# A change to a kernel

A Trainium2 kernel in Tile for eight cores. Each change is traced through the code before it is run; then its result is given, and at the end why.

## The inputs

From the reference program:

~~~python
D_MODEL = 1024
BATCH = 1
SEQ = 128
DEPTH = 2
DEC_BATCH = 1
DEC_SEQ = 1024
PAST_LEN = 256
GRID_W = 64
N_MIXERS = 2
N_GLA_LAYERS = (DEPTH + N_MIXERS - 1) // N_MIXERS
N_FNET_LAYERS = DEPTH // N_MIXERS
GLA_HEADS = 4
GLA_QK = D_MODEL // 2
GLA_V = D_MODEL
GLA_DK = GLA_QK // GLA_HEADS
GLA_DV = GLA_V // GLA_HEADS
GATE_RANK = 16
GATE_TAU = 16.0
CHUNK = 64
GLA_IN = 2 * GLA_QK + 2 * GLA_V + 2 * GATE_RANK
FNET_GROUPS = 4
FNET_GW = D_MODEL // FNET_GROUPS
FFN_DIM = 2816
CONV_W = 3
EPS = 1e-6
kernel_name = "hybrid_gla_fnet_diffusion_step"
_drawn_inputs = setup_float32
def setup_float32(seed: int = 0) -> dict:
    key = jax.random.key(0)
    ks = jax.random.split(key, 24)
    f32 = jnp.float32
    nrm = lambda k, shape, s: jax.random.normal(k, shape, f32) * s
    D = D_MODEL
    return {
        'x_prompt': nrm(ks[0], (BATCH, SEQ, D), 1.0),
        'x_sample': nrm(ks[1], (DEC_BATCH, DEC_SEQ, D), 1.0),
        'state_gla': nrm(ks[2], (DEC_BATCH, N_GLA_LAYERS, 2, GLA_HEADS, GLA_DK, GLA_DV), 0.5),
        'c': nrm(ks[3], (DEC_BATCH, D), 1.0),
        'c_ctx': nrm(ks[4], (D,), 1.0),
        'norm_mix_g': 1.0 + nrm(ks[5], (DEPTH, D), 0.02),
        'norm_ffn_g': 1.0 + nrm(ks[6], (DEPTH, D), 0.02),
        'w_mod': nrm(ks[7], (DEPTH, D, 6 * D), 0.5 * D ** -0.5),
        'b_mod': nrm(ks[8], (DEPTH, 6 * D), 0.02),
        'gla_w_in': nrm(ks[9], (N_GLA_LAYERS, D, GLA_IN), D ** -0.5),
        'gla_w_g2': nrm(ks[10], (N_GLA_LAYERS, 2, GATE_RANK, GLA_QK), GATE_RANK ** -0.5),
        'gla_b_g': nrm(ks[11], (N_GLA_LAYERS, 2, GLA_QK), 0.1),
        'gla_norm_g': 1.0 + nrm(ks[12], (N_GLA_LAYERS, GLA_DV), 0.02),
        'gla_w_o': nrm(ks[13], (N_GLA_LAYERS, GLA_V, D), GLA_V ** -0.5),
        'fnet_w_in': nrm(ks[14], (N_FNET_LAYERS, D, D), D ** -0.5),
        'fnet_w_o': nrm(ks[15], (N_FNET_LAYERS, D, D), D ** -0.5),
        'ffn_w_up': nrm(ks[16], (DEPTH, D, 2 * FFN_DIM), D ** -0.5),
        'ffn_conv_w': nrm(ks[17], (DEPTH, CONV_W, FFN_DIM), CONV_W ** -0.5),
        'ffn_conv_b': nrm(ks[18], (DEPTH, FFN_DIM), 0.02),
        'ffn_w_down': nrm(ks[19], (DEPTH, FFN_DIM, D), FFN_DIM ** -0.5),
        'final_norm_g': 1.0 + nrm(ks[20], (D,), 0.02),
    }
def setup_float32(seed=0):
    import zlib
    import numpy as np
    out = dict(_drawn_inputs(seed))
    spreads = {}
    factors = {'state_gla': 8.0,
     'norm_ffn_g': 7.225,
     'gla_norm_g': 8.0,
     'ffn_conv_b': 8.0,
     'final_norm_g': 2.946}
    for name, (base, spread) in spreads.items():
        noise = np.random.default_rng([zlib.crc32(name.encode()), seed]).standard_normal(out[name].shape)
        drawn = base * np.exp(spread * noise) if base else spread * noise
        out[name] = __import__('jax').numpy.asarray(drawn.astype(out[name].dtype))
    for name, factor in factors.items():
        out[name] = (out[name] * factor).astype(out[name].dtype)
    return out
def setup_inputs():
    return {k: jnp.asarray(v).astype(jnp.bfloat16) for k, v in setup_float32(0).items()}
~~~

## The kernel

This version passes the check below. Parts that the changes do not touch are left out, as marked.

~~~python
import numpy as np
import ml_dtypes
from concourse import bass, mybir
BF = mybir.dt.bfloat16
F32 = mybir.dt.float32
OP = mybir.AluOpType
AF = mybir.ActivationFunctionType
AX = mybir.AxisListType
ALL = [list(range(8))]
C8 = ("core_a", "core_b", "hbm")
T = 144
FB = [(0, 128), (128, 128), (256, 96)]
def input_shard_spec():
    return {
        "x_prompt": (None, C8, None),
        "x_sample": (None, C8, None),
        "state_gla": (None, None, None, ("core_a", "core_b"), None, "hbm"),
        "c": (None, C8),
        "c_ctx": (C8,),
        "w_mod": (None, C8, None),
        "ffn_conv_w": (None, None, C8),
        "ffn_conv_b": (None, C8),
        "ffn_w_down": (None, C8, None),
    }
def _tables():
    p = np.arange(128)
    ident = np.eye(128)
    blk = (p[:, None] // 64) == (p[None, :] // 64)
    mf = (blk & (p[:, None] <= p[None, :])).astype(np.float64)
    mb = (blk & (p[:, None] >= p[None, :])).astype(np.float64)
    sf = ((p[:, None] <= np.arange(16)[None, :])).astype(np.float64)
    sb = ((p[:, None] >= np.arange(16)[None, :]) & (p[:, None] < 16)).astype(np.float64)
    ones = np.ones((128, 128))
    c = np.arange(256)
    ang = 2 * np.pi * ((c[:, None] * c[None, :]) % 256) / 256
    ccp = (np.cos(ang) / 16).reshape(2, 128, 256).transpose(1, 0, 2).reshape(128, 512)
    scp = (-np.sin(ang) / 16).reshape(2, 128, 256).transpose(1, 0, 2).reshape(128, 512)
    t = np.arange(128)
    a1 = 2 * np.pi * ((t[:, None] * t[None, :]) % 128) / 128
    cx = np.cos(a1) / np.sqrt(128)
    sx = np.sin(a1) / np.sqrt(128)
    small = np.concatenate([ident, ones, mf, mb, sf, sb, ccp, scp, cx, sx], axis=1)
    t = np.arange(512)
    m = np.arange(512)
    big = np.zeros((128, 4, 2, 2, 512))
    for par in range(2):
        a2 = 2 * np.pi * ((t[:, None] * (2 * m + par)[None, :]) % 1024) / 1024
        for cs, fn in enumerate((np.cos, np.sin)):
            big[:, :, par, cs, :] = (fn(a2) / 32).reshape(4, 128, 512).transpose(1, 0, 2)
    return small.astype(ml_dtypes.bfloat16), big.reshape(128, 8192).astype(ml_dtypes.bfloat16)
def kernel(tc, ins, outs):
    nc = tc.nc
    V, S, P, G = nc.vector, nc.scalar, nc.tensor, nc.gpsimd
    ET = mybir.EngineType
    small_np, big_np = _tables()
    small_d = nc.inline_tensor(small_np)
    big_d = nc.inline_tensor(big_np)
    pid = nc.partition_id()
    SYNC = mybir.DependencyInfo(mybir.DependencyClass.Sync, mybir.DependencyReason.DATA)
    with tc.sbuf_pool(name="sb", bufs=1) as sp, tc.psum_pool(name="ps", bufs=8) as pp, \
            tc.manual_schedule(engines={ET.PE, ET.Activation, ET.DVE, ET.SP}):
        def sb(shape, dt=BF, name=None, tag=None, bufs=1):
            return sp.tile(shape, dt, name=name, tag=tag or name, bufs=bufs)
        def ps(dt=F32):
            return pp.tile([128, 512 if dt == F32 else 1024], dt, name="ps", tag="ps")
        def ld(out, in_, eng=None, after=None):
            i = (eng or nc.sync).dma_start(out=out, in_=in_)
            if after is not None:
                tc.add_manual_dep(i.ins, after.ins.name, SYNC)
            return i
        chain = []
        st = {}
        def ldc(out, in_, n=3):
            i = ld(out, in_, after=chain[-n] if len(chain) >= n else None)
            chain.append(i)
            return i
        def coll(dst, src, pat, kind):
            with tc.collective(replica_groups=ALL, shared_outs=[dst], sems=1) as cc:
                (recv,) = cc.sems
                inc = cc.remote_dma_broadcast_einops(dst, src, remote_sem=recv, **{kind: pat})
                cc.wait_inc(recv, inc, acquire=[dst])
        def a2a(dst, src):
            coll(dst, src, "R p S f -> S p R f", "rearrange")
        def ag(dst, src):
            coll(dst, src, "R p f -> S p R f", "repeat")
        def warm(n):
            if n <= 0:
                return
            p = ps()
            for _ in range(n):
                P.matmul(p[:, 0:512], cst[:, 128:256], cst[:, 0:512], start=True, stop=True)
        def TT(o, a, b, op):
            return V.tensor_tensor(o, a, b, op)
        NLE = "natural_log_exp_and_others"
        SIL = "silu_and_others"
        cst = sb([128, small_np.shape[1]], BF, "cst")
        xl = sb([128, 1024], BF, "xl", tag="act", bufs=3)
        xc = sb([16, 1024], BF, "xc", tag="og")
        craw = sb([128, 2], BF, "craw")
        vrows = sb([128, 128], BF, "vrows")
        vrows2 = sb([10, 128], BF, "vrows2")
        cwr = sb([8, 352], BF, "cwr", tag="tmp")
        wm0 = sb([128, 6144], BF, "wm0")
        wqk = sb([128, 8, 1056], BF, "wqk")
        wv = sb([128, 8, 1024], BF, "wv")
        wr = sb([128, 8, 1024], BF, "wr")
        wo = sb([128, 8, 1024], BF, "wo")
# ... lines 108 to 111 left out
        V.memset(w2[:], 0.0)
        G1 = sb([128, 5632], BF, "G1", tag="wu")
        vct = sb([128, 1024], BF, "vct")
        ksct = G1[:, 3200:4224].rearrange("p (a t) -> p a t", a=8)
# ... lines 116 to 118 left out
        V.memset(ssq[:], 1.0)
        wiv = ins["gla_w_in"][0].rearrange("(k p) n -> p k n", p=128)
        wov = ins["gla_w_o"][0].rearrange("(k p) n -> p k n", p=128)
        ld(craw[:, 0:1], ins["c"][0].rearrange("(p a) -> p a", a=1), nc.scalar)
        S.preload_act_table_set(SIL)
        ld(craw[:, 1:2], ins["c_ctx"][:].rearrange("(p a) -> p a", a=1))
# ... lines 125 to 135 left out
        ident = cst[:, 0:128]
# ... lines 137 to 141 left out
        cxT = cst[:, 1568:1696]
        sxT = cst[:, 1696:1824]
# ... lines 144 to 146 left out
        MOD = sb([128, 96, 2], F32, "MOD")
        BM = sb([128, 128], F32, "BM")
        BM2 = sb([128, 64], F32, "BM2")
        mp = sb([128, 96, 2], F32, "mp")
        mall = sb([128, 8, 112], F32, "mall")
        def mods_part(b0, b1, w, cs):
            p = ps()
            for b in range(b0, b1):
                P.matmul(p[:, (b - b0) * 2:(b - b0) * 2 + 2], w[:, (b % 48) * 128 - cs:(b % 48) * 128 + 128 - cs], sc[:], start=True, stop=True)
            return V.tensor_copy(mp[:, b0:b1, :].rearrange("p a b -> p (a b)"), p[:, 0:(b1 - b0) * 2])
        def mods_ag(b0, b1):
            n = (b1 - b0) * 2
            ag(mall[:, :, 0:n], mp[:, b0:b1, :].rearrange("p a b -> p (a b)"))
        def mods_sum(b0, b1):
            n = (b1 - b0) * 2
            mv = MOD[:, b0:b1, :].rearrange("p a b -> p (a b)")
            V.tensor_reduce(mv, mall[:, :, 0:n].rearrange("p r f -> p f r"), AX.X, OP.add)
            TT(MOD[:, b0:b1, :], MOD[:, b0:b1, :], BM[:, b0:b1].unsqueeze(2).to_broadcast([128, b1 - b0, 2]), OP.add)
        ev = mods_part(0, 16, wm0, 0)
        mods_ag(0, 16)
        pt = ps(BF)
# ... lines 168 to 207 left out
        def rstd_of(sqv, w, out, n=1024.0):
            p = ps()
            for k in range(8):
                P.matmul(p[:, 0:w], ones, sqv[:, k, :], start=(k == 0), stop=(k == 7))
            S.activation(out, p[:, 0:w], AF.Ln, bias=epst[:], scale=1.0 / n)
            S.activation(out, out, AF.Exp, scale=-0.5)
        def gain(l, j, goff):
            g = sb([128, 8, 2], F32, f"G{l}{j}")
            b0 = l * 48 + (j + 1) * 8
            V.scalar_tensor_tensor(g[:], MOD[:, b0:b0 + 8, :], 1.0, BM[:, goff:goff + 8].unsqueeze(2).to_broadcast([128, 8, 2]), OP.add, OP.mult)
            b1 = l * 48 + j * 8
            return g, MOD[:, b1:b1 + 8, :]
        mods_sum(0, 16)
        g, bb = gain(0, 0, 96)
# ... lines 222 to 227 left out
        TT(hT[:, :, 128:144], hct[:], bb[:, :, 1:2].to_broadcast([128, 8, 16]), OP.add)
        def proj(w, c0, rhs, nb, evict, group=2, wd=T):
            for b in range(0, nb, group):
                p = ps()
                for i in range(group):
                    for k in range(8):
                        P.matmul(p[:, i * wd:(i + 1) * wd], w[:, k, c0 + (b + i) * 128:c0 + (b + i + 1) * 128], rhs(k), start=(k == 0), stop=(k == 7))
                evict(b, p)
# ... lines 236 to 243 left out
        PP = sb([128, 2, 4 * T + 1], F32, "PP", tag="u")
# ... lines 245 to 260 left out
        KS = G1[:, 1152:2176].rearrange("p (a t) -> p a t", a=8)
        kst = G1[:, 2176:3200].rearrange("p (a t) -> p a t", a=8)
        El = G1[:, 4224:5248].rearrange("p (a t) -> p a t", a=8)
        KSC = G1[:, 5248:5376].rearrange("p (a t) -> p a t", a=8)
# ... lines 265 to 273 left out
        EAB = sb([128, 4, 8, 128], BF, "EAB", tag="yrB")
        E1, E2, Ep, Em = EAB[:, 0], EAB[:, 1], EAB[:, 2], EAB[:, 3]
        Ec1 = sb([128, 8, 16], BF, "Ec1")
        Ec2 = sb([128, 8, 16], BF, "Ec2")
        Ecd = sb([128, 8, 16], BF, "Ecd")
        QS = sb([128, 8, 128], BF, "QS", tag="act", bufs=3)
        W3 = sb([128, 3072], BF, "W3", tag="wd")
        QD, KD, XL = (W3[:, i * 1024:(i + 1) * 1024].rearrange("p (a t) -> p a t", a=8) for i in range(3))
        QC = sb([128, 8, 16], BF, "QC")
        KDC = sb([128, 8, 16], BF, "KDC")
# ... lines 284 to 290 left out
        M_ = lambda o, a, b: TT(o, a, b, OP.mult)
        vt = sb([128, 1024], BF, "vt", tag="act", bufs=3)
        def vproj(b):
            p = ps()
            for i in range(2):
                for k in range(8):
                    P.matmul(p[:, i * T:(i + 1) * T], wv[:, k, (b + i) * 128:(b + i + 1) * 128], hT[:, k, :], start=(k == 0), stop=(k == 7))
            S.copy(f2(vT[:, b:2 + b, :]), p[:, 0:2 * T])
        def GD(z):
            zs, X, PS_, PI_ = zsl[z], (PIz if z == 0 else PSz)[z], PSz[z], PIz[z]
            GT = lambda o, a, b: G.tensor_tensor(o, a, b, OP.subtract)
            for i in range(2):
                GT(Dd[:, zs, 64 * i:64 * i + 64], X[:, :, 64 * i:64 * i + 64], bc(PI_[:, :, 64 * i + 31:64 * i + 32], 64))
            GT(Dl[:, zs, :], X[:, :, 0:128], bc(PI_[:, :, 63:64], 128))
            if z == 1:
                GT(D2[:, zs, :], X[:, :, 0:128], bc(PI_[:, :, 127:128], 128))
                GT(Dc2[:, zs, :], X[:, :, 128:144], bc(PI_[:, :, 143:144], 16))
            else:
                GT(D1[:, zs, :], X[:, :, 0:128], bc(PS_[:, :, 0:1], 128))
                GT(Dc1[:, zs, :], X[:, :, 128:144], bc(PS_[:, :, 128:129], 16))
# ... lines 311 to 341 left out
        pv = ps(BF)
# ... lines 343 to 386 left out
        RS = sb([128, 8, T], BF, "RS")
        proj(wr, 0, hk, 8, lambda b, p: rsb.append(p))
        S.activation(Ep, Dd, AF.Exp, scale=r16)
        S.activation(Em, Dd, AF.Exp, scale=-r16)
# ... lines 391 to 402 left out
        def chain_step(ch, c, eng=V):
            src, dst, u = (c, c + 1, c) if ch % 2 == 0 else (8 - c, 7 - c, 7 - c)
            eng.scalar_tensor_tensor(Sh[ch][:, dst, :], Sh[ch][:, src, :], dcv[ch // 2][:, u, ch % 2:ch % 2 + 1], (UrL, UrC)[ch // 2][:, u, (ch % 2) * 128:(ch % 2) * 128 + 128], OP.mult, OP.add)
        for hs, sgn in ((slice(0, 64), -r16), (slice(64, 128), r16)):
            S.activation(El[:, :, hs], Dl[:, :, hs], AF.Exp, scale=sgn)
        c0 = 0
# ... lines 409 to 431 left out
        def ctx_chain(c0, c1):
            for c in range(c0, c1):
                for ch in range(2, 4):
                    chain_step(ch, c)
            V.tensor_copy(SsC[:, c0:c1, 0:128], Sh[2][:, c0:c1, :])
            V.tensor_copy(SsC[:, 8 - c1:8 - c0, 128:256], Sh[3][:, 9 - c1:9 - c0, :])
        A = sb([128, 8, 128], BF, "A")
# ... lines 439 to 459 left out
        def ctx_prep():
            M_(QC[:, z0, :], qc, Ec1[:, z0, :])
            M_(QC[:, z1, :], qc, Ec2[:, z1, :])
            M_(KDC[:, z0, :], kc, Ecd[:, z0, :])
            M_(KDC[:, z1, :], kc, Ecd[:, z1, :])
        def ctx_qk():
            p = ps()
            for s in range(8):
                P.matmul(p[0:16, s * 16:(s + 1) * 16], KDC[:, s, :], QC[:, s, :], start=True, stop=True)
            for z in range(2):
                TT(Ac[0:16, 4 * z:4 * z + 4, :], p[0:16, 64 * z:64 * z + 64].rearrange("p (h t) -> p h t", h=4), mask16[z][0:16].unsqueeze(1).to_broadcast([16, 4, 16]), OP.mult)
        pt = ps(BF)
# ... lines 472 to 474 left out
        V.tensor_copy(BM2[:, 0:26], pt[:, 0:26])
        V.tensor_copy(BM2[0:96, 26:34], pt[0:96, 26:34])
        for b in range(2):
            V.tensor_scalar(RS[:, b:8:2, :], RS[:, b:8:2, :], BM2[:, 8 + b:9 + b], None, OP.mult)
        SaL, SaC = Sall[:, 0], Sall[:, 1]
        og = sb([128, 8, T], BF, "og")
        osq = W3[:, 0:1152].rearrange("p (a t) -> p a t", a=8)
        xg2 = sb([128, 8, T], F32, "xg2", tag="xg")
        HALF = ((0, 64), (64, 80), (64, 64), (128, 16))
        PARTS = (((0, 64, 0),), ((0, 64, 0), (64, 80, 1)), ((0, 64, 0),), ((0, 16, 1),))
        orstd = sb([128, 4, T], F32, "orstd")
        def o_mm(gr):
            c0, w = HALF[gr]
            p = ps()
            vv, AA, qq, ss, cc = (vct, Ac, QC, SaC, 0) if gr == 3 else (vt, A, QS, SaL, c0)
            for blk in range(8):
                h = blk // 2
                o = p[:, blk * w:(blk + 1) * w]
                for z in range(2):
                    P.matmul(o, vv[:, blk * 128:(blk + 1) * 128], AA[:, 4 * z + h, cc:cc + w], start=(z == 0), stop=False)
                for z in range(2):
                    P.matmul(o, ss[:, blk, z * 128:(z + 1) * 128], qq[:, 4 * z + h, cc:cc + w], start=False, stop=(z == 1))
            pv = p[:, 0:8 * w].rearrange("p (b t) -> p b t", b=8)
            return pv
        def o_sq(gr, pv):
            c0, w = HALF[gr]
            S.activation(osq[:, :, c0:c0 + w], pv, AF.Square)
        def o_norm(gr):
            c0, w = HALF[gr]
            p = ps()
            for h in range(4):
                for a in range(2):
                    P.matmul(p[:, h * w:(h + 1) * w], ones, osq[:, 2 * h + a, c0:c0 + w], start=(a == 0), stop=(a == 1))
            rv = orstd[:, :, c0:c0 + w]
            S.activation(rv, p[:, 0:4 * w].rearrange("p (h t) -> p h t", h=4), AF.Ln, bias=epst[:], scale=1.0 / 256)
            S.activation(rv, rv, AF.Exp, scale=-0.5)
        def o_mul(gr, pv):
            c0, w = HALF[gr]
            ot = sb([128, 8, 80], F32, "ot", tag="tmp")
            for a in range(2):
                TT(ot[:, a:8:2, 0:w], pv[:, a:8:2, :], orstd[:, :, c0:c0 + w], OP.mult)
            TT(og[:, :, c0:c0 + w], ot[:, :, 0:w], RS[:, :, c0:c0 + w], OP.mult)
        def gadd(hf, d0, nd, pv, l, j):
            c0, w = HALF[hf]
            tmp = sb([128, 8, 80], F32, "tmp")
            gt = MOD[:, l * 48 + j * 8 + d0:l * 48 + j * 8 + d0 + nd, :]
            for a, b, g in PARTS[hf]:
                TT(tmp[:, 0:nd, a:b], pv[:, :, a:b], gt[:, :, g:g + 1].to_broadcast([128, nd, b - a]), OP.mult)
            xv = xT[:, d0:d0 + nd, c0:c0 + w]
            st["ev"] = TT(xv, tmp[:, 0:nd, 0:w], xv, OP.add)
            S.activation(sq[:, d0:d0 + nd, c0:c0 + w], xv, AF.Square)
        def proj_half(hf, w_, src, evict):
            c0, w = HALF[hf]
            for d0 in (0, 4):
                nd = 4
                p = ps()
                for i in range(nd):
                    for k in range(8):
                        P.matmul(p[:, i * w:(i + 1) * w], w_[:, k, (d0 + i) * 128:(d0 + i + 1) * 128], src[:, k, c0:c0 + w] if src.shape[2] == T else src[:, k, :], start=(k == 0), stop=(k == 7))
                evict(d0, nd, p[:, 0:nd * w].rearrange("p (d t) -> p d t", d=nd))
        def norm_half(hf, gb, dst, w0=4, w1=0, mid=None):
            c0, w = HALF[hf]
            g, bb = gb
            xgv = xg2[:, :, c0:c0 + w]
            for a, b, q in PARTS[hf]:
                TT(xgv[:, :, a:b], xT[:, :, c0 + a:c0 + b], g[:, :, q:q + 1].to_broadcast([128, 8, b - a]), OP.mult)
            rs = sb([128, T], F32, "rstd", bufs=2)
            warm(w0)
            rstd_of(sq[:, :, c0:c0 + w], w, rs[:, 0:w])
            warm(w1)
            if mid:
                mid()
            TT(xgv, xgv, rs[:, 0:w].unsqueeze(1).to_broadcast([128, 8, w]), OP.mult)
            for a, b, q in PARTS[hf]:
                TT(dst[:, :, a:b], xgv[:, :, a:b], bb[:, :, q:q + 1].to_broadcast([128, 8, b - a]), OP.add)
        def hhalf(hf):
            return sb([128, 8, HALF[hf][1]], BF, f"h{'AB'[hf]}", tag=("vct", "hB")[hf])
        def ffn_in(hf, gb):
            hh = hhalf(hf)
            norm_half(hf, gb, hh)
            w = HALF[hf][1]
            H = sb([128, 8, 8 * w], BF, f"H{'AB'[hf]}", tag=f"H{'AB'[hf]}")
            ag(H[:], f2(hh[:]))
            return H[:].rearrange("p r (k t) -> p r k t", k=8)
        def load_up(l, after=None):
            wu = sb([128, 8, 2, 352], BF, f"wu{l}", tag="wu")
            src = ins["ffn_w_up"][l].rearrange("(k p) n -> p k n", p=128)
            ld(wu[:, :, 0, :], src[:, :, bass.ds(pid * 352, 352)], after=after)
            ld(wu[:, :, 1, :], src[:, :, bass.ds(pid * 352 + 2816, 352)])
            return wu
        def load_down(l):
            wd = sb([128, 3, 1024], BF, f"wd{l}", tag="wd")
            ld(wd[:, 0:2, :], ins["ffn_w_down"][l, 0:256].rearrange("(b p) n -> p b n", p=128))
            ld(wd[0:96, 2, :], ins["ffn_w_down"][l, 256:352, :])
            return wd
        wu0 = load_up(0, evq)
        h0 = sb([128, 1152], BF, "h0", tag="h")
        HB0 = sb([128, 5120], BF, "HB0", tag="HB")
        HA0 = sb([128, 4096], BF, "HA0", tag="HA")
        Hs = {0: HA0[:], 2: HB0[:, 0:4096], 3: HB0[:, 4096:5120]}
        hs = {0: h0[:, 0:512], 2: h0[:, 512:1024], 3: h0[:, 1024:1152]}
        Hk = {g: Hs[g].rearrange("p (r k t) -> p r k t", r=8, k=8) for g in Hs}
        hv = {g: hs[g].rearrange("p (k t) -> p k t", k=8) for g in hs}
        def ffn0_ag(g):
            ag(Hs[g].rearrange("p (r f) -> p r f", r=8), hs[g])
        pvA = o_mm(0)
        o_sq(0, pvA)
# ... lines 582 to 584 left out
        o_sq(2, pvB)
        warm(7)
        o_norm(2)
        warm(1)
        S.activation(Ec1[:, 0:4, :], Dc1[:, 0:4, :], AF.Exp, scale=r16)
        S.activation(Ec2[:, 4:8, :], Dc2[:, 4:8, :], AF.Exp, scale=-r16)
        S.activation(Ecd[:, 0:4, :], Dc1[:, 0:4, :], AF.Exp, scale=-r16)
        S.activation(Ecd[:, 4:8, :], Dc2[:, 4:8, :], AF.Exp, scale=r16)
        o_mul(0, pvA)
        mods_sum(16, 40)
        gb0 = gain(0, 3, 112)
        ga = lambda g: lambda d0, nd, pv: gadd(g, d0, nd, pv, 0, 2)
        proj_half(0, wo, og, ga(0))
        norm_half(0, gb0, hv[0], 0, 0, lambda: o_mul(2, pvB))
        ffn0_ag(0)
        V.memset(Sh[2][:, 0, :], 0.0)
        V.memset(Sh[3][:, 8, :], 0.0)
        ctx_chain(0, 2)
        proj_half(2, wo, og, ga(2))
        norm_half(2, gb0, hv[2], 7, 2, lambda: ctx_chain(2, 4))
        ffn0_ag(2)
        ctx_chain(4, 8)
        ctx_prep()
        a2a(Sall[:, 1], SsC)
        S.copy(fin[:, 0:128], Sh[2][:, 8, :])
        S.copy(fin[:, 128:256], Sh[3][:, 0, :])
        gate = []
        epst2 = ssq[:, 0:1]
        def cwb(l, b):
            n = FB[b][1]
            return [BM2[0:n, 10 + b * 8 + l * 3 + t:11 + b * 8 + l * 3 + t] for t in range(3)] + [BM2[0:n, 16 + b * 8 + l:17 + b * 8 + l]]
        def up_mm(wu, b, w, rhs, out):
            o, n = FB[b]
            for k in range(8):
                P.matmul(out[0:n], wu[:, k, w, o:o + n], rhs(k), start=(k == 0), stop=(k == 7))
        def conv_lat(l, b, p):
            n = FB[b][1]
            w0, w1, w2_, cb_ = cwb(l, b)
            act = sb([128, 8, 64], F32, "act", tag="act", bufs=3)
            src = p[0:n, :].rearrange("p (r t) -> p r t", t=64)
            dst = act[0:n]
            S.activation(dst, src, AF.Identity, bias=cb_, scale=w1)
            V.scalar_tensor_tensor(dst[:, :, 1:64], src[:, :, 0:63], w0, dst[:, :, 1:64], OP.mult, OP.add)
            V.scalar_tensor_tensor(dst[:, :, 0:63], src[:, :, 1:64], w2_, dst[:, :, 0:63], OP.mult, OP.add)
            return act
        def fin_lat(b, act, pg, u):
            n = FB[b][1]
            sa = sb([128, 8, 64], BF, "sa", bufs=2)
            S.activation(sa[0:n], act[0:n], AF.Silu)
            TT(u[0:n, b, :, 0:64], sa[0:n], pg[0:n, :].rearrange("p (r t) -> p r t", t=64), OP.mult)
        def up_lat(l, wu, H, u, bs=(0, 1, 2)):
            for b in bs:
                pa, pg = ps(), ps()
                up_mm(wu, b, 0, lambda k: H[:, :, k, 0:64], pa)
                up_mm(wu, b, 1, lambda k: H[:, :, k, 0:64], pg)
                fin_lat(b, conv_lat(l, b, pa), pg, u)
        def up_ctx(l, wu, H):
            bk = []
            cb = sb([128, 3, 130], F32, "cb", tag="act", bufs=3)
            actc = sb([128, 3, 128], F32, "actc", tag="act", bufs=3)
            V.memset(cb[:, :, 0:130:129], 0.0)
            for b in range(3):
                n = FB[b][1]
                w0, w1, w2_, cb_ = cwb(l, b)
                p = ps()
                for w in range(2):
                    up_mm(wu, b, w, lambda k: H[:, :, k, :], p[:, w * 128:(w + 1) * 128])
                bk.append(p)
                ac, c = actc[0:n, b], cb[0:n, b]
                S.copy(c[:, 1:129], p[0:n, 0:128])
                S.activation(ac, c[:, 1:129], AF.Identity, bias=cb_, scale=w1)
                V.scalar_tensor_tensor(ac, c[:, 0:128], w0, ac, OP.mult, OP.add)
                V.scalar_tensor_tensor(ac, c[:, 2:130], w2_, ac, OP.mult, OP.add)
            return bk, actc
        def fin_ctx(bk, actc, u):
            sac = sb([128, 3, 128], BF, "sac", tag="sa", bufs=2)
            S.activation(sac[:, 0:2], actc[:, 0:2], AF.Silu)
            S.activation(sac[0:96, 2], actc[0:96, 2], AF.Silu)
            for b in range(3):
                n = FB[b][1]
                TT(u[0:n, b, :, 64:80], sac[0:n, b].rearrange("p (r t) -> p r t", t=16), bk[b][0:n, 128:256].rearrange("p (r t) -> p r t", t=16), OP.mult)
        def down_d(hf, wd, u, d, ys, dd, ei):
            wt = HALF[hf][1]
            for i in ((0,) if hf == 0 else (0, 1)):
                nr = 8 if hf == 0 else 4
                p = ps()
                for b, (o, n) in enumerate(FB):
                    P.matmul(p[:, 0:nr * wt], wd[0:n, b, d * 128:(d + 1) * 128], u[0:n, b, 4 * i:4 * i + nr, :].rearrange("p r t -> p (r t)"), start=(b == 0), stop=(b == 2))
                e = (S.copy if hf or ei % 2 else V.tensor_copy)
                e(ys[:, 4 * i:4 * i + nr, dd * wt:(dd + 1) * wt], p[:, 0:nr * wt].rearrange("p (r t) -> p r t", t=wt))
        def sum_piece(hf, yr, d0, l):
            wt = HALF[hf][1]
            p = ps()
            for r in range(8):
                P.matmul(p[:, 0:4 * wt], ident, yr[:, r, :], start=(r == 0), stop=(r == 7))
            gadd(hf, d0, 4, p[:, 0:4 * wt].rearrange("p (d t) -> p d t", d=4), l, 5)
        def sum_tree(yr, d0, l):
            t1 = sb([128, 4, 256], BF, "t1", tag="act", bufs=3)
            t2 = sb([128, 2, 256], F32, "t2", tag="act", bufs=3)
            TT(t1[:], yr[:, 0:4], yr[:, 4:8], OP.add)
            TT(t2[:], t1[:, 0:2], t1[:, 2:4], OP.add)
            TT(t2[:, 0], t2[:, 0], t2[:, 1], OP.add)
            gadd(0, d0, 4, t2[:, 0].rearrange("p (d t) -> p d t", d=4), l, 5)
        def new_u():
            U = sb([128, 3456], BF, "u", tag="u")
            return U[:, 0:1536].rearrange("p (b r t) -> p b r t", b=3, r=8), U[:, 1536:3456].rearrange("p (b r t) -> p b r t", b=3, r=8)
        def ffn(l, wu, wd, uA, uB, HB, HC, mid_down, pre_sum, next_half):
            bk, actc = up_ctx(l, wu, HC)
            mid_down()
            Y = []
            for hf in range(2):
                nm = "AB"[hf]
                w4 = 4 * HALF[hf][1]
                YS = sb([128, 2, 8, w4], BF, f"YS{nm}", tag=f"ys{nm}")
                YR = sb([128, 2, 8, w4], BF, f"YR{nm}", tag=f"yr{nm}")
                Y.append((YS, YR))
            (YSA, YRA), (YSB, YRB) = Y
            for d in range(8):
                down_d(0, wd, uA, d, YSA[:, d // 4], d % 4, d)
                if d == 0:
                    fin_ctx(bk, actc, uB)
                if d % 4 == 3:
                    a2a(YRA[:, d // 4], YSA[:, d // 4])
            S.preload_act_table_set(NLE)
            for d in range(8):
                down_d(1, wd, uB, d, YSB[:, d // 4], d % 4, d)
                if d % 4 == 3:
                    a2a(YRB[:, d // 4], YSB[:, d // 4])
                if d == 0:
                    pre_sum()
                if d == 1:
                    sum_tree(YRA[:, 0], 0, l)
                if d == 5:
                    sum_tree(YRA[:, 1], 4, l)
            next_half(0)
            for i in range(2):
                sum_piece(1, YRB[:, i], 4 * i, l)
            next_half(1)
        fw = sb([128, 8, 1024], BF, "fw", tag="wqk")
        fo = sb([128, 8, 1024], BF, "fo", tag="wo")
        tab = sb([128, 4, 2, 2, 512], BF, "tab", tag="wv")
        wm1 = sb([128, 6144], BF, "wm1", tag="wr")
        fall = sb([128, 8, 256], BF, "fall", tag="yrB")
        def mid_up0():
            ld(wm1[:], ins["w_mod"][1], after=gate[0])
            ld(fw[:], ins["fnet_w_in"][0].rearrange("(k p) n -> p k n", p=128))
            st["wd"] = load_down(0)
            ag(fall[:], fin[:])
            for z in range(2):
                for h in range(4):
                    ld(outs[2][0, 0, z, h].rearrange("k (a d) -> k a d", a=2), fall[:, 2 * h:2 * h + 2, z * 128:(z + 1) * 128])
            ld(tab[:].rearrange("p a b c d -> p (a b c d)"), big_d[:, :])
            ld(cst[:, 544:1824], small_d[:, 544:1824])
        def mid_down0():
            mods_part(40, 48, wm0, 0)
            mods_part(48, 96, wm1, 0)
            mods_ag(40, 96)
        def pre_sum0():
            mods_sum(40, 96)
            st["gb"] = gain(1, 0, 104)
            st["gb2"] = gain(1, 3, 120)
        ur = sb([128, 8, T], BF, "ur", tag="og")
        def fnet_in(hf):
            hh = hhalf(hf)
            norm_half(hf, st["gb"], hh, 0 if hf == 0 else 3, 8)
            c0, w = HALF[hf]
            u_ = sb([128, 8, w], BF, f"us{hf}", tag=("h", "orstd")[hf])
            evs = []
            proj_half(hf, fw, hh, lambda d0, nd, pv: evs.append(S.copy(u_[:, d0:d0 + nd, :], pv)))
            if hf == 1:
                fov = ins["fnet_w_o"][0].rearrange("(k p) n -> p k n", p=128)
                for i in range(2):
                    ld(fo[:, :, 512 * i:512 * i + 512], fov[:, :, 512 * i:512 * i + 512], after=evs[-1])
            a2a(ur[:, :, c0:c0 + w], u_[:])
        uA, uB = new_u()
        Ha = lambda k: Hk[0][:, :, k, :]
        pg, ac = [], []
        def upa(b, w):
            p = ps()
            up_mm(wu0, b, w, Ha, p)
            if w:
                pg.append(p)
            else:
                ac.append(conv_lat(0, b, p))
        upa(0, 0)
        upa(0, 1)
        upa(1, 0)
        ctx_qk()
        upa(1, 1)
        gate.append(S.copy(epst2, epst[:]))
        upa(2, 0)
        pvC = o_mm(3)
        o_sq(3, pvC)
        upa(2, 1)
        o_norm(3)
        o_mul(3, pvC)
        pa, pgb = ps(), ps()
        up_mm(wu0, 0, 0, lambda k: Hk[2][:, :, k, :], pa)
        proj_half(3, wo, og, ga(3))
        up_mm(wu0, 0, 1, lambda k: Hk[2][:, :, k, :], pgb)
        norm_half(3, gb0, hv[3], 0)
        ffn0_ag(3)
        S.preload_act_table_set(SIL)
        for b in range(3):
            fin_lat(b, ac[b], pg[b], uA)
        fin_lat(0, conv_lat(0, 0, pa), pgb, uB)
        up_lat(0, wu0, Hk[2], uB, (1, 2))
        ld(wm0[:, 5120:6144], ins["w_mod"][0, :, 5120:6144])
        mid_up0()
        ffn(0, wu0, st["wd"], uA, uB, Hk[2], Hk[3], mid_down0, pre_sum0, fnet_in)
        uc = sb([128, 128], BF, "uc", tag="QC")
        V.tensor_copy(uc[:].rearrange("p (r t) -> p r t", t=16), ur[:, :, 128:144])
        pt = ps(BF)
        for r in range(8):
            P.transpose(pt[:, r * 128:(r + 1) * 128], ur[:, r, 0:128], ident)
        pt2 = ps(BF)
        P.transpose(pt2[:, 0:128], uc[:], ident)
        uab = sb([128, 2, 512], BF, "uab", tag="A")
        uct = sb([128, 128], BF, "uct", tag="KDC")
        uhi = sb([128, 512], BF, "uhi", tag="tmp")
        S.copy(uhi[:], pt[:, 512:1024])
        TT(uab[:, 0, :], pt[:, 0:512], uhi[:], OP.add)
        TT(uab[:, 1, :], pt[:, 0:512], uhi[:], OP.subtract)
        S.copy(uct[:], pt2[:, 0:128])
        VS0 = sb([128, 8, 2, 64], BF, "VS0", tag="ysA")
        VS1 = sb([128, 8, 2, 80], BF, "VS1", tag="ysB")
        VR0 = sb([128, 8, 2, 64], BF, "VR0", tag="yrA")
        VR1 = sb([128, 8, 2, 80], BF, "VR1", tag="yrB")
        for cs_ in range(2):
            p = ps()
            P.matmul(p[:, 0:128], uct[:], (cxT, sxT)[cs_], start=True, stop=True)
            V.tensor_copy(VS1[:, :, cs_, 64:80], p[:, 0:128].rearrange("p (r t) -> p r t", t=16))
        f3 = lambda ap: ap.rearrange("p r a t -> p r (a t)")
        for par, VS, VR in ((0, VS0, VR0), (1, VS1, VR1)):
            for cs_ in range(2):
                p = ps()
                for t in range(4):
                    P.matmul(p[:], uab[:, par, t * 128:(t + 1) * 128], tab[:, t, par, cs_, :], start=(t == 0), stop=(t == 3))
                ev = (V.tensor_copy if cs_ else S.copy)(VS[:, :, cs_, 0:64], p[:].rearrange("p (r t) -> p r t", t=64))
            a2a(f3(VR[:]), f3(VS[:]))
        wu1 = load_up(1, ev)
        wd1 = load_down(1)
        fT = sb([128, 8, T], BF, "fT", tag="RS")
        for par, VR in ((0, VR0), (1, VR1)):
            w = 64 if par == 0 else 80
            for g0 in ((0,) if par == 0 else (0, 2)):
                ng = 4 if par == 0 else 2
                p = ps()
                for gi in range(ng):
                    for o in range(2):
                        n = 0
                        for tb, cs_ in ((ccT, 0), (scT, 1)):
                            for c in range(2):
                                P.matmul(p[:, (gi * 2 + o) * w:(gi * 2 + o + 1) * w], tb[:, c, o * 128:(o + 1) * 128], VR[:, 2 * (g0 + gi) + c, cs_, :], start=(n == 0), stop=(n == 3))
                                n += 1
                pv = p[:, 0:2 * ng * w].rearrange("p (b t) -> p b t", t=w)
                (S.copy if par == 0 or g0 else V.tensor_copy)(fT[:, 2 * g0:2 * g0 + 2 * ng, par:128:2], pv[:, :, 0:64])
                if par:
                    S.copy(fT[:, 2 * g0:2 * g0 + 2 * ng, 128:144], pv[:, :, 64:80])
        proj_half(0, fo, fT, lambda d0, nd, pv: gadd(0, d0, nd, pv, 1, 2))
        HA1 = ffn_in(0, st["gb2"])
        proj_half(1, fo, fT, lambda d0, nd, pv: gadd(1, d0, nd, pv, 1, 2))
        HB1 = ffn_in(1, st["gb2"])
        S.preload_act_table_set(SIL)
        def final(hf):
            c0, w = HALF[hf]
            yT = sb([128, 8, w], BF, f"yT{hf}", tag=("vct", "hB")[hf])
            xgv = xg2[:, :, c0:c0 + w]
            TT(xgv, xT[:, :, c0:c0 + w], BM2[:, 0:8].unsqueeze(2).to_broadcast([128, 8, w]), OP.mult)
            rs = sb([128, T], F32, "rstd", bufs=2)
            rstd_of(sq[:, :, c0:c0 + w], w, rs[:, 0:w])
            TT(yT[:], xgv, rs[:, 0:w].unsqueeze(1).to_broadcast([128, 8, w]), OP.mult)
            pt = ps(BF)
            for k in range(8):
                P.transpose(pt[0:w, k * 128:(k + 1) * 128], yT[:, k, :], ident)
            yl = sb([80, 1024], BF, f"yl{hf}", tag="og" if hf == 0 else "RS")
            S.copy(yl[0:w, 0:512], pt[0:w, 0:512])
            V.tensor_copy(yl[0:w, 512:1024], pt[0:w, 512:1024])
            ya = sb([w, 8, 1024], BF, f"ya{hf}", tag="wv" if hf == 0 else "wqk")
            ag(ya[:], yl[0:w, :])
            ov = outs[1][0].rearrange("(r p) d -> p r d", p=128)
            ld(ov[c0:c0 + 64], ya[0:64])
            if hf == 1:
                ld(outs[0][0].rearrange("(r p) d -> p r d", p=16), ya[64:80])
        uA1, uB1 = new_u()
        up_lat(1, wu1, HA1, uA1)
        up_lat(1, wu1, HB1, uB1)
        ffn(1, wu1, wd1, uA1, uB1, HB1[:, :, :, 0:64], HB1[:, :, :, 64:80], lambda: None, lambda: None, final)
~~~

## The check

Each version is built for the chip and then run in the instruction-level simulator with its race detector on. The run must end, and the outputs must be finite and agree with the reference within bounds. A version can fail by a data race, a semaphore race, a deadlock, NaN or inf, wrong values, a read of memory that it has not written, or a refusal by the build. The simulator fills memory that was never written with NaN and refuses most reads of bytes that still belong to an earlier tile. Tile gives a tile its slot at its first write; tiles of one tag take their slots in the order in which the code first writes them, while other ready work may be reordered; a deadlock over slots is found when the kernel is built.

## Change 1, to the kernel above

~~~diff
--- before.py
+++ after.py
@@ -42,11 +42,12 @@
     small = np.concatenate([ident, ones, mf, mb, sf, sb, ccp, scp, cx, sx], axis=1)
     t = np.arange(512)
     m = np.arange(512)
-    big = np.zeros((128, 4, 2, 2, 512))
+    big = np.zeros((128, 4, 2, 2, 2, 256))
     for par in range(2):
         a2 = 2 * np.pi * ((t[:, None] * (2 * m + par)[None, :]) % 1024) / 1024
         for cs, fn in enumerate((np.cos, np.sin)):
-            big[:, :, par, cs, :] = (fn(a2) / 32).reshape(4, 128, 512).transpose(1, 0, 2)
+            v = (fn(a2) / 32).reshape(4, 128, 8, 2, 32).transpose(1, 0, 3, 2, 4).reshape(128, 4, 2, 256)
+            big[:, :, :, par, cs, :] = v
     return small.astype(ml_dtypes.bfloat16), big.reshape(128, 8192).astype(ml_dtypes.bfloat16)
 def kernel(tc, ins, outs):
     nc = tc.nc
@@ -546,7 +547,7 @@
                 mid()
             TT(xgv, xgv, rs[:, 0:w].unsqueeze(1).to_broadcast([128, 8, w]), OP.mult)
             for a, b, q in PARTS[hf]:
-                TT(dst[:, :, a:b], xgv[:, :, a:b], bb[:, :, q:q + 1].to_broadcast([128, 8, b - a]), OP.add)
+                st["hC"] = TT(dst[:, :, a:b], xgv[:, :, a:b], bb[:, :, q:q + 1].to_broadcast([128, 8, b - a]), OP.add)
         def hhalf(hf):
             return sb([128, 8, HALF[hf][1]], BF, f"h{'AB'[hf]}", tag=("vct", "hB")[hf])
         def ffn_in(hf, gb):
@@ -650,12 +651,16 @@
                 for w in range(2):
                     up_mm(wu, b, w, lambda k: H[:, :, k, :], p[:, w * 128:(w + 1) * 128])
                 bk.append(p)
+                S.copy(cb[0:n, b, 1:129], p[0:n, 0:128])
+                S.activation(actc[0:n, b], cb[0:n, b, 1:129], AF.Identity, bias=cb_, scale=w1)
+            return bk, actc, cb
+        def conv_ctx(l, actc, cb):
+            for b in range(3):
+                n = FB[b][1]
+                w0, w1, w2_, cb_ = cwb(l, b)
                 ac, c = actc[0:n, b], cb[0:n, b]
-                S.copy(c[:, 1:129], p[0:n, 0:128])
-                S.activation(ac, c[:, 1:129], AF.Identity, bias=cb_, scale=w1)
                 V.scalar_tensor_tensor(ac, c[:, 0:128], w0, ac, OP.mult, OP.add)
                 V.scalar_tensor_tensor(ac, c[:, 2:130], w2_, ac, OP.mult, OP.add)
-            return bk, actc
         def fin_ctx(bk, actc, u):
             sac = sb([128, 3, 128], BF, "sac", tag="sa", bufs=2)
             S.activation(sac[:, 0:2], actc[:, 0:2], AF.Silu)
@@ -670,7 +675,7 @@
                 p = ps()
                 for b, (o, n) in enumerate(FB):
                     P.matmul(p[:, 0:nr * wt], wd[0:n, b, d * 128:(d + 1) * 128], u[0:n, b, 4 * i:4 * i + nr, :].rearrange("p r t -> p (r t)"), start=(b == 0), stop=(b == 2))
-                e = (S.copy if hf or ei % 2 else V.tensor_copy)
+                e = (S.copy if (hf and not (i and d == 7)) or ei % 2 else V.tensor_copy)
                 e(ys[:, 4 * i:4 * i + nr, dd * wt:(dd + 1) * wt], p[:, 0:nr * wt].rearrange("p (r t) -> p r t", t=wt))
         def sum_piece(hf, yr, d0, l):
             wt = HALF[hf][1]
@@ -688,9 +693,8 @@
         def new_u():
             U = sb([128, 3456], BF, "u", tag="u")
             return U[:, 0:1536].rearrange("p (b r t) -> p b r t", b=3, r=8), U[:, 1536:3456].rearrange("p (b r t) -> p b r t", b=3, r=8)
-        def ffn(l, wu, wd, uA, uB, HB, HC, mid_down, pre_sum, next_half):
-            bk, actc = up_ctx(l, wu, HC)
-            mid_down()
+        def ffn(l, wu, wd, uA, uB, HB, HC, pre_sum, next_half):
+            bk, actc, cb = up_ctx(l, wu, HC)
             Y = []
             for hf in range(2):
                 nm = "AB"[hf]
@@ -702,6 +706,8 @@
             for d in range(8):
                 down_d(0, wd, uA, d, YSA[:, d // 4], d % 4, d)
                 if d == 0:
+                    conv_ctx(l, actc, cb)
+                if d == 1:
                     fin_ctx(bk, actc, uB)
                 if d % 4 == 3:
                     a2a(YRA[:, d // 4], YSA[:, d // 4])
@@ -722,18 +728,23 @@
             next_half(1)
         fw = sb([128, 8, 1024], BF, "fw", tag="wqk")
         fo = sb([128, 8, 1024], BF, "fo", tag="wo")
-        tab = sb([128, 4, 2, 2, 512], BF, "tab", tag="wv")
+        tab = sb([128, 4, 2, 2, 2, 256], BF, "tab", tag="wv")
         wm1 = sb([128, 6144], BF, "wm1", tag="wr")
         fall = sb([128, 8, 256], BF, "fall", tag="yrB")
+        fov = ins["fnet_w_o"][0].rearrange("(k p) n -> p k n", p=128)
         def mid_up0():
             ld(wm1[:], ins["w_mod"][1], after=gate[0])
             ld(fw[:], ins["fnet_w_in"][0].rearrange("(k p) n -> p k n", p=128))
             st["wd"] = load_down(0)
+            ld(fo[:, :, 0:512], fov[:, :, 0:512])
+            ld(fo[:, :, 512:1024], fov[:, :, 512:1024], after=st["hC"])
+            tv = tab[:].rearrange("p a b c d e -> p (a b c d e)")
+            for i in range(2):
+                ld(tv[:, 4096 * i:4096 * i + 4096], big_d[:, 4096 * i:4096 * i + 4096])
             ag(fall[:], fin[:])
             for z in range(2):
                 for h in range(4):
                     ld(outs[2][0, 0, z, h].rearrange("k (a d) -> k a d", a=2), fall[:, 2 * h:2 * h + 2, z * 128:(z + 1) * 128])
-            ld(tab[:].rearrange("p a b c d -> p (a b c d)"), big_d[:, :])
             ld(cst[:, 544:1824], small_d[:, 544:1824])
         def mid_down0():
             mods_part(40, 48, wm0, 0)
@@ -751,10 +762,11 @@
             u_ = sb([128, 8, w], BF, f"us{hf}", tag=("h", "orstd")[hf])
             evs = []
             proj_half(hf, fw, hh, lambda d0, nd, pv: evs.append(S.copy(u_[:, d0:d0 + nd, :], pv)))
-            if hf == 1:
-                fov = ins["fnet_w_o"][0].rearrange("(k p) n -> p k n", p=128)
-                for i in range(2):
-                    ld(fo[:, :, 512 * i:512 * i + 512], fov[:, :, 512 * i:512 * i + 512], after=evs[-1])
+            if hf == 0:
+                st["wu1"] = load_up(1, evs[-1])
+                st["wd1"] = load_down(1)
+            else:
+                warm(7)
             a2a(ur[:, :, c0:c0 + w], u_[:])
         uA, uB = new_u()
         Ha = lambda k: Hk[0][:, :, k, :]
@@ -784,51 +796,55 @@
         up_mm(wu0, 0, 1, lambda k: Hk[2][:, :, k, :], pgb)
         norm_half(3, gb0, hv[3], 0)
         ffn0_ag(3)
+        ld(wm0[:, 5120:6144], ins["w_mod"][0, :, 5120:6144])
+        mid_up0()
         S.preload_act_table_set(SIL)
         for b in range(3):
             fin_lat(b, ac[b], pg[b], uA)
         fin_lat(0, conv_lat(0, 0, pa), pgb, uB)
-        up_lat(0, wu0, Hk[2], uB, (1, 2))
-        ld(wm0[:, 5120:6144], ins["w_mod"][0, :, 5120:6144])
-        mid_up0()
-        ffn(0, wu0, st["wd"], uA, uB, Hk[2], Hk[3], mid_down0, pre_sum0, fnet_in)
+        up_lat(0, wu0, Hk[2], uB, (1,))
+        mid_down0()
+        up_lat(0, wu0, Hk[2], uB, (2,))
+        ffn(0, wu0, st["wd"], uA, uB, Hk[2], Hk[3], pre_sum0, fnet_in)
         uc = sb([128, 128], BF, "uc", tag="QC")
         V.tensor_copy(uc[:].rearrange("p (r t) -> p r t", t=16), ur[:, :, 128:144])
-        pt = ps(BF)
-        for r in range(8):
-            P.transpose(pt[:, r * 128:(r + 1) * 128], ur[:, r, 0:128], ident)
+        nid = sb([128, 128], BF, "nid", tag="Ec1")
+        V.tensor_scalar(nid[:], ident, -1.0, None, OP.mult)
+        uab = sb([128, 2, 512], BF, "uab", tag="A")
+        uct = sb([128, 128], BF, "uct", tag="KDC")
+        for sg, mt in enumerate((ident, nid[:])):
+            p = ps()
+            for r in range(4):
+                P.matmul(p[:, r * 128:(r + 1) * 128], ur[:, r, 0:128], ident, start=True, stop=False)
+                P.matmul(p[:, r * 128:(r + 1) * 128], ur[:, 4 + r, 0:128], mt, start=False, stop=True)
+            (V.tensor_copy if sg else S.copy)(uab[:, sg, :], p[:])
         pt2 = ps(BF)
         P.transpose(pt2[:, 0:128], uc[:], ident)
-        uab = sb([128, 2, 512], BF, "uab", tag="A")
-        uct = sb([128, 128], BF, "uct", tag="KDC")
-        uhi = sb([128, 512], BF, "uhi", tag="tmp")
-        S.copy(uhi[:], pt[:, 512:1024])
-        TT(uab[:, 0, :], pt[:, 0:512], uhi[:], OP.add)
-        TT(uab[:, 1, :], pt[:, 0:512], uhi[:], OP.subtract)
-        S.copy(uct[:], pt2[:, 0:128])
+        warm(2)
         VS0 = sb([128, 8, 2, 64], BF, "VS0", tag="ysA")
         VS1 = sb([128, 8, 2, 80], BF, "VS1", tag="ysB")
         VR0 = sb([128, 8, 2, 64], BF, "VR0", tag="yrA")
         VR1 = sb([128, 8, 2, 80], BF, "VR1", tag="yrB")
-        for cs_ in range(2):
-            p = ps()
-            P.matmul(p[:, 0:128], uct[:], (cxT, sxT)[cs_], start=True, stop=True)
-            V.tensor_copy(VS1[:, :, cs_, 64:80], p[:, 0:128].rearrange("p (r t) -> p r t", t=16))
         f3 = lambda ap: ap.rearrange("p r a t -> p r (a t)")
-        for par, VS, VR in ((0, VS0, VR0), (1, VS1, VR1)):
+        for hf, VS, VR in ((0, VS0, VR0), (1, VS1, VR1)):
             for cs_ in range(2):
                 p = ps()
-                for t in range(4):
-                    P.matmul(p[:], uab[:, par, t * 128:(t + 1) * 128], tab[:, t, par, cs_, :], start=(t == 0), stop=(t == 3))
-                ev = (V.tensor_copy if cs_ else S.copy)(VS[:, :, cs_, 0:64], p[:].rearrange("p (r t) -> p r t", t=64))
+                for par in range(2):
+                    for t in range(4):
+                        P.matmul(p[:, par * 256:par * 256 + 256], uab[:, par, t * 128:(t + 1) * 128], tab[:, t, hf, par, cs_, :], start=(t == 0), stop=(t == 3))
+                (V.tensor_copy if cs_ else S.copy)(VS[:, :, cs_, 0:64].rearrange("p r (j a) -> p a r j", a=2), p[:].rearrange("p (a r j) -> p a r j", a=2, r=8))
             a2a(f3(VR[:]), f3(VS[:]))
-        wu1 = load_up(1, ev)
-        wd1 = load_down(1)
+            if hf == 0:
+                S.copy(uct[:], pt2[:, 0:128])
+                for cs_ in range(2):
+                    p = ps()
+                    P.matmul(p[:, 0:128], uct[:], (cxT, sxT)[cs_], start=True, stop=True)
+                    V.tensor_copy(VS1[:, :, cs_, 64:80], p[:, 0:128].rearrange("p (r t) -> p r t", t=16))
         fT = sb([128, 8, T], BF, "fT", tag="RS")
-        for par, VR in ((0, VR0), (1, VR1)):
-            w = 64 if par == 0 else 80
-            for g0 in ((0,) if par == 0 else (0, 2)):
-                ng = 4 if par == 0 else 2
+        def chdft(hf, VR):
+            c0, w = HALF[hf]
+            for g0 in ((0,) if hf == 0 else (0, 2)):
+                ng = 4 if hf == 0 else 2
                 p = ps()
                 for gi in range(ng):
                     for o in range(2):
@@ -838,10 +854,12 @@
                                 P.matmul(p[:, (gi * 2 + o) * w:(gi * 2 + o + 1) * w], tb[:, c, o * 128:(o + 1) * 128], VR[:, 2 * (g0 + gi) + c, cs_, :], start=(n == 0), stop=(n == 3))
                                 n += 1
                 pv = p[:, 0:2 * ng * w].rearrange("p (b t) -> p b t", t=w)
-                (S.copy if par == 0 or g0 else V.tensor_copy)(fT[:, 2 * g0:2 * g0 + 2 * ng, par:128:2], pv[:, :, 0:64])
-                if par:
-                    S.copy(fT[:, 2 * g0:2 * g0 + 2 * ng, 128:144], pv[:, :, 64:80])
+                S.copy(fT[:, 2 * g0:2 * g0 + 2 * ng, c0:c0 + w], pv)
+        wu1, wd1 = st["wu1"], st["wd1"]
+        warm(4)
+        chdft(0, VR0)
         proj_half(0, fo, fT, lambda d0, nd, pv: gadd(0, d0, nd, pv, 1, 2))
+        chdft(1, VR1)
         HA1 = ffn_in(0, st["gb2"])
         proj_half(1, fo, fT, lambda d0, nd, pv: gadd(1, d0, nd, pv, 1, 2))
         HB1 = ffn_in(1, st["gb2"])
@@ -854,19 +872,23 @@
             rs = sb([128, T], F32, "rstd", bufs=2)
             rstd_of(sq[:, :, c0:c0 + w], w, rs[:, 0:w])
             TT(yT[:], xgv, rs[:, 0:w].unsqueeze(1).to_broadcast([128, 8, w]), OP.mult)
-            pt = ps(BF)
-            for k in range(8):
-                P.transpose(pt[0:w, k * 128:(k + 1) * 128], yT[:, k, :], ident)
-            yl = sb([80, 1024], BF, f"yl{hf}", tag="og" if hf == 0 else "RS")
-            S.copy(yl[0:w, 0:512], pt[0:w, 0:512])
-            V.tensor_copy(yl[0:w, 512:1024], pt[0:w, 512:1024])
-            ya = sb([w, 8, 1024], BF, f"ya{hf}", tag="wv" if hf == 0 else "wqk")
-            ag(ya[:], yl[0:w, :])
-            ov = outs[1][0].rearrange("(r p) d -> p r d", p=128)
-            ld(ov[c0:c0 + 64], ya[0:64])
-            if hf == 1:
-                ld(outs[0][0].rearrange("(r p) d -> p r d", p=16), ya[64:80])
+            yl = sb([80, 2, 512], BF, f"yl{hf}", tag="og" if hf == 0 else "RS")
+            ya = sb([w, 2, 8, 512], BF, f"ya{hf}", tag="wv" if hf == 0 else "wqk")
+            for i in range(2):
+                pt = ps(BF)
+                for k in range(4):
+                    P.transpose(pt[0:w, k * 128:(k + 1) * 128], yT[:, 4 * i + k, :], ident)
+                (V.tensor_copy if i else S.copy)(yl[0:w, i], pt[0:w, 0:512])
+            with tc.collective(replica_groups=ALL, shared_outs=[ya[:, 0], ya[:, 1]], sems=2) as cc:
+                inc = [cc.remote_dma_broadcast_einops(ya[:, i], yl[0:w, i], remote_sem=cc.sems[i], repeat="R p f -> S p R f") for i in range(2)]
+                for i in range(2):
+                    cc.wait_inc(cc.sems[i], inc[i], acquire=[ya[:, i]])
+            for i in range(2):
+                ov = outs[1][0].rearrange("(r p) d -> p r d", p=128)
+                ld(ov[c0:c0 + 64, :, 512 * i:512 * i + 512], ya[0:64, i])
+                if hf == 1:
+                    ld(outs[0][0].rearrange("(r p) d -> p r d", p=16)[:, :, 512 * i:512 * i + 512], ya[64:80, i])
         uA1, uB1 = new_u()
         up_lat(1, wu1, HA1, uA1)
         up_lat(1, wu1, HB1, uB1)
-        ffn(1, wu1, wd1, uA1, uB1, HB1[:, :, :, 0:64], HB1[:, :, :, 64:80], lambda: None, lambda: None, final)
+        ffn(1, wu1, wd1, uA1, uB1, HB1[:, :, :, 0:64], HB1[:, :, :, 64:80], lambda: None, final)
~~~

### Trace

1. The hunks, in order.
   - `_tables`: `big` becomes (128,4,2,2,2,256), indexed p, t, hf, par, cs, column.
   - `norm_half`: stores its last TT in `st["hC"]`.
   - `up_ctx` / `conv_ctx`: the two DVE tap instructions move out; `cb`, `actc` (tag "act") live longer.
   - `down_d`: the eviction engine choice changes.
   - `ffn`: loses `mid_down`; `conv_ctx` at d=0, `fin_ctx` at d=1.
   - `mid_up0`: `fo` (tag "wo") loads here; `tab` (tag "wv") loads in two halves before `ag(fall...)`.
   - `fnet_in`: hf 0 loads `wu1`, `wd1` (tags "wu", "wd"); hf 1 warms.
   - Main: `mid_up0` and `mid_down0` move earlier.
   - FNet: transposes become matmuls with `ident` and new `nid` (tag "Ec1"); the latent split is by token half; `chdft` fills `fT`.
   - `final`: two half-column broadcasts in one collective with `sems=2`.

2. Table layout. Column m of 512 is reshaped (8,2,32), so m = 64r + 32hf + j. `transpose(1, 0, 3, 2, 4)` gives p, t, hf, r, j, and the last two merge into 256. The target slice `big[:, :, :, par, cs, :]` is (128,4,2,256), which agrees. Frequency is 2m+par = 128r + 64hf + 2j + par. The flat size is 4·2·2·2·256 = 8192, the width of `big_d` and of `tv`. Each load covers 4096 columns, so all of `tab` is written.

3. Eviction of that product. For hf=0, cs=0, par 0 fills `p[:, 0:256]` and par 1 fills `p[:, 256:512]`, one 2 KiB bank. Does par 1's `start=(t == 0)` damage par 0? It clears written bits over the bank, not data (the Trainium skill's PSUM page), and par 0's four matmuls are already complete in PE order. The source view is a, r, j with j=32; the destination `"p r (j a) -> p a r j"` puts it at 2j+a, which equals the token offset 2j+par. Both views are [128,2,8,32], three free dimensions with dim 0 as partitions, so the operand is legal. Rank r receives tokens 64hf..64hf+63 of its own 128.

4. The matmul transposes. `P.matmul(p[...], ur[:, r, 0:128], ident, start=True, stop=False)` computes the transpose of block r; the second adds block 4+r times `ident` or `nid`. At r=3 the columns are 384:512. The start for each new r comes after the previous pair has ended, so no open group loses its bits. sg 0 yields the sum and sg 1 the difference, as `uab` held before. One engine evacuates each bank. `nid` is 256 bytes, the size of `Ec1`; `Ec1`'s last printed reader is `M_(QC[:, z0, :], qc, Ec1[:, z0, :])` in `ctx_prep`, far earlier. DVE writes `nid` before PE reads it.

5. Who writes all of `VS1`? Columns 0:64 come from the hf=1 evictions. Columns 64:80 come from the context product, written after the hf=0 a2a and before the hf=1 a2a. `uct` is written by `S.copy(uct[:], pt2[:, 0:128])` just before PE uses it. `pt2` stays live over one warm bank and two product banks, well under eight.

6. `chdft`. hf=0: 8 blocks × 64 = 512 columns, into `fT[:, 0:8, 0:64]`. hf=1: g0=0 and 2, 4 blocks × 80 = 320 columns each, into `fT[..., 64:144]`, whose last 16 are the context tokens. Does `proj_half(0, fo, fT, ...)` read unwritten columns, being placed before `chdft(1, VR1)`? It reads `src[:, k, c0:c0 + w]` = 0:64, all written by `chdft(0)`. `proj_half(1)` follows `chdft(1)`. Closed.

7. Earlier loads.
   - `fo` replaces `wo`: its last reader, `proj_half(3, wo, og, ga(3))`, precedes `mid_up0()`.
   - `wd` replaces `W3`: the last `osq` read is in `o_norm(3)`, also earlier.
   - `st["hC"]` was set by `norm_half(3, ...)`.
   - `fall`'s source `fin` was copied long before.
   - `cst[:, 544:1824]` is loaded earlier; the crossed code (`fin_lat`, `conv_lat`, `up_lat`) reads no `cst`, and `warm` uses columns 0:512.
   - Left-out lines may alias these buffers, but the crossed window is printed and touches none of them.

8. Can SP and PE block each other? PE's `mods_part(48, 96, wm1, 0)` waits for the `wm1` DMA. That DMA waits for `gate[0]`, an ACT copy placed before `upa(2, 0)`, and for `wr`'s readers. Later SP entries wait on `hC` and the `fall` exchange, both of which come before PE's `mods_part` in program order. `wm0[:, 5120:6144]` is the range for blocks 40..47 and is loaded just before. No cycle appears. `mods_ag(40, 96)` uses n=112, the width of `mall`; `mods_sum(16, 40)` has already read it, and `pre_sum0` reads the new sums later.

9. Context convolution. `up_ctx` still does the memset of columns 0 and 129, the copy and the Identity. `conv_ctx` reads `cb` and updates `actc`. With three "act" slots, does delay cause a slot cycle? The next users are `t1`, `t2` in the second `down_d` loop, after `fin_ctx` in every engine's order. DVE at d=0 does its `down_d` copy and then the taps; ACT does Silu at d=1. The three `bk` banks stay held for one more d, leaving five. `uB` is complete before the first `down_d(1, ...)`.

10. `down_d` expression. For hf=1, i=1, d=7 the parenthesis is false, but `ei % 2` is 1, so `S.copy` is still chosen. Nothing changes; every other case agrees with the former choice.

11. `wu1`, `wd1`. `next_half(0)` runs after all sixteen d-steps, so `wd0`'s last reader and `up_ctx`'s `wu0` reads precede the new writes. `evs[-1]` exists after `proj_half`'s two evictions. The `st["wu1"], st["wd1"]` read follows `ffn(0, ...)`. Both `ffn` calls pass nine arguments for nine parameters.

12. Final exchange. `yl[0:w, i]` is [w,512] and `ya[:, i]` is [w,8,512], fitting "R p f -> S p R f". Could one arrival satisfy the other wait? Each broadcast has its own `cc.sems[i]` and its own `wait_inc(cc.sems[i], inc[i], acquire=[ya[:, i]])`, so no. The two halves are disjoint within each partition (8192 bytes each), and each output DMA reads only its acquired half. Transposes use `yT[:, 4 * i + k, :]`, giving output columns 512i+128k. `ya` is 16384 bytes, under the 16896 of "wqk" and equal to "wv". How the builder treats two views of one tile in `shared_outs` is not shown; earlier calls already pass views such as `Sall[:, 1]`.

13. Weighing: no fault was found. Order, values and slots agree at each place. The riskiest new access is the pair of remote writes into one `ya` tile under two semaphores, closed by the per-half `wait_inc` with `acquire=[ya[:, i]]`. Next is the early half-`fT` read, closed by `c0:c0 + w`. The forecast is a pass, with the residual risk in the two-semaphore collective.

Verdict before the run: it passes the check (chance of passing: 83 in 100).

### Result

The version passed the check.

## Why change 1 passed

A near version read memory that it had not written, or went out of bounds:

~~~text
concourse.bass_interp.WorkerFailure: Worker process crashed during simulation: 1 (exit code 1), 2 (exit code 1), 3 (exit code 1), 4 (exit code 1), 5 (exit code 1), 6 (exit code 1), 7 (exit code 1), 8 (exit code 1)
Worker 1 raised RuntimeError: Attempt to read data for sbuf tensor wm0_118 (id: 13) accessed memory that's uninitialized
(The other workers' errors are in this exception's `raised`, and on stderr.)
~~~

From that version to this one:

~~~diff
--- before.py
+++ after.py
@@ -797,4 +797,6 @@
         norm_half(3, gb0, hv[3], 0)
         ffn0_ag(3)
+        ld(wm0[:, 5120:6144], ins["w_mod"][0, :, 5120:6144])
+        mid_up0()
         S.preload_act_table_set(SIL)
         for b in range(3):
@@ -804,6 +806,4 @@
         mid_down0()
         up_lat(0, wu0, Hk[2], uB, (2,))
-        ld(wm0[:, 5120:6144], ins["w_mod"][0, :, 5120:6144])
-        mid_up0()
         ffn(0, wu0, st["wd"], uA, uB, Hk[2], Hk[3], pre_sum0, fnet_in)
         uc = sb([128, 128], BF, "uc", tag="QC")
~~~

The easiest place to break was the modulation work that change 1 pulls ahead of `ffn`. `mid_down0()` now stands between `up_lat(0, wu0, Hk[2], uB, (1,))` and `up_lat(0, wu0, Hk[2], uB, (2,))`. Its first call, `mods_part(40, 48, wm0, 0)`, reads `wm0` columns `(b % 48) * 128` onward, that is 5120 to 6143.

Exactly those columns are written by `ld(wm0[:, 5120:6144], ins["w_mod"][0, :, 5120:6144])`. In the passing version that load, and `mid_up0()`, which loads all of `wm1`, stand right after `ffn0_ag(3)`, before the reader. Tile tracks a read against writes already traced, so the matmuls wait for the DMA.

The near version is the same except that both lines stand after `mid_down0()`. The reads of columns 5120 to 6143 are then traced with no earlier printed write, so nothing makes PE wait and the bytes are still unwritten. The message names this tensor: `sbuf tensor wm0_118` "accessed memory that's uninitialized". It gives no columns or instruction, and the earlier `wm0` loads are in lines left out, but the diff supplies the pairing. The two moved lines are all that differs, only the first of them writes `wm0`, and the only reader of `wm0` between its two places is `mods_part(40, 48, wm0, 0)`. `wm1` would have been read before its load as well, in the next call. The rule comes from the code and the message.

On a chip. No chip run of this version is shown, and a pass in the simulator leaves that open.

The trace in hindsight. Step 8 decided it: it placed the `wm0` load "just before" the blocks 40..47 matmuls and named `wm1`'s load.

Step 7 holds on `cst`: `warm` reads `cst[:, 0:512]` and `cst[:, 128:256]`, no `warm` call stands in the crossed window, and the loaded columns start at 544.

False: step 1, "the eviction engine choice changes" in `down_d`. Only the expression changes; as step 10 works out, the same engine is chosen in every case. Step 11's count of nine arguments for nine parameters holds.

Step 12's doubt about two views in `shared_outs` is settled by the result for the simulator. Step 13's ranking named the two-semaphore exchange as riskiest, not the moved load. Steps 7 and 12 rest partly on left-out lines or unseen builder behaviour.

To carry over. When a change moves a matmul group earlier in a Tile kernel, check that every load of the columns it reads is also moved ahead of it in the code.
